# A change to a kernel

A Trainium2 kernel in raw Bass. Each change is traced through the code before it is run; then its result is given, and at the end why.

## The inputs

From the reference program:

~~~python
D_MODEL = 1024
BATCH = 1
SEQ = 512
DEPTH = 1
HGRN_HEADS = 4
HGRN_HEAD_DIM = 128
HGRN_WIDTH = HGRN_HEADS * HGRN_HEAD_DIM
HGRN_CHUNK = 64
FOX_HEADS = 8
FOX_HEAD_DIM = 64
FOX_WIDTH = FOX_HEADS * FOX_HEAD_DIM
FOX_QBLOCK = 128
PEER_HEADS = 8
PEER_DK = 256
PEER_DK_HALF = PEER_DK // 2
N_KEYS = 128
N_EXPERTS = N_KEYS * N_KEYS
PEER_TOPK = 16
PEER_CHUNK = 128
RMS_EPS = 1e-6
_IN_SIZES = (HGRN_WIDTH, HGRN_WIDTH, HGRN_WIDTH, HGRN_WIDTH,
             FOX_WIDTH, FOX_WIDTH, FOX_WIDTH, FOX_HEADS,
             D_MODEL, D_MODEL)
IN_WIDTH = sum(_IN_SIZES)
IN_SPLITS = tuple(int(v) for v in np.cumsum(_IN_SIZES)[:-1])
kernel_name = "hgrn2_fox_gated_peer_block"
_drawn_inputs = setup_inputs
def setup_inputs(seed: int = 0) -> dict:
    key = jax.random.key(seed)
    ks = jax.random.split(key, 16)
    f32 = jnp.float32
    nrm = lambda k, shape, s: jax.random.normal(k, shape, f32) * s
    return {
        "x": nrm(ks[0], (BATCH, SEQ, D_MODEL), 1.0),
        "norm_mix_w": 1.0 + nrm(ks[1], (DEPTH, D_MODEL), 0.02),
        "w_in": nrm(ks[2], (DEPTH, D_MODEL, IN_WIDTH), D_MODEL ** -0.5),
        "hgrn_lb_logits": nrm(ks[3], (DEPTH + 1, HGRN_WIDTH), 0.5),
        "hgrn_norm_w": 1.0 + nrm(ks[4], (DEPTH, HGRN_WIDTH), 0.02),
        "fox_f_bias": 2.0 + nrm(ks[5], (DEPTH, FOX_HEADS), 0.5),
        "w_branch_hgrn": nrm(ks[6], (DEPTH, HGRN_WIDTH, D_MODEL), HGRN_WIDTH ** -0.5),
        "w_branch_fox": nrm(ks[7], (DEPTH, FOX_WIDTH, D_MODEL), FOX_WIDTH ** -0.5),
        "w_out": nrm(ks[8], (DEPTH, D_MODEL, D_MODEL), D_MODEL ** -0.5),
        "norm_ffn_w": 1.0 + nrm(ks[9], (DEPTH, D_MODEL), 0.02),
        "peer_w_q": nrm(ks[10], (DEPTH, D_MODEL, PEER_HEADS * PEER_DK), D_MODEL ** -0.5),
        "peer_sub_keys": nrm(ks[11], (DEPTH, PEER_HEADS, 2, N_KEYS, PEER_DK_HALF), PEER_DK_HALF ** -0.5),
        "peer_u": nrm(ks[12], (DEPTH, N_EXPERTS, D_MODEL), D_MODEL ** -0.5),
        "peer_v": nrm(ks[13], (DEPTH, N_EXPERTS, D_MODEL), 0.5),
        "norm_final_w": 1.0 + nrm(ks[14], (D_MODEL,), 0.02),
    }
def setup_inputs(seed=0):
    import zlib
    import numpy as np
    out = dict(_drawn_inputs(seed))
    spreads = {}
    factors = {'hgrn_norm_w': 3.012, 'norm_final_w': 2.874}
    for name, (base, spread) in spreads.items():
        noise = np.random.default_rng([zlib.crc32(name.encode()), seed]).standard_normal(out[name].shape)
        drawn = base * np.exp(spread * noise) if base else spread * noise
        out[name] = __import__('jax').numpy.asarray(drawn.astype(out[name].dtype))
    for name, factor in factors.items():
        out[name] = (out[name] * factor).astype(out[name].dtype)
    return out
~~~

## The kernel

This version passes the check below. Parts that the changes do not touch are left out, as marked.

~~~python
import concourse.bass as bass
from concourse import mybir
from contextlib import ExitStack
F32 = mybir.dt.float32
F32R = mybir.dt.float32r
BF16 = mybir.dt.bfloat16
U32 = mybir.dt.uint32
ALU = mybir.AluOpType
ACT = mybir.ActivationFunctionType
AX = mybir.AxisListType
P = 128
D = 1024
T = 512
KD = D // P
NT = T // P
HH, HF = 4, 8
DHF = 64
PH = 8
NK = 128
NC = NK
TOPK = 16
EPS = 1e-6
W = KD * P
LOWEST = -3.0e38
RAW, SPL, RING = 4, 8, 4
LEAD = 4
LOAD_LEAD = 7
# ... lines 28 to 42 left out
NQ = PH * 2
U0 = WQ0 + NQ
V0 = U0 + NC
N_UNITS = V0 + NC
# ... lines 47 to 53 left out
TB = 32
QUAD = 4
TS = 3
DT = T - P
S0 = TS * P
TILES = [3, 0, 1, 2]
SLOTS = PH * TOPK
# ... lines 61 to 66 stand in the diff
    lo = 2 * (n - HG_STEP0)
    return [e for e in (lo, lo + 1) if 0 <= e < EV * HH]
def exp_slot(e):
    return ((e // EV) * LEVELS + e % EV) % 3
def spl_slot(n):
    return n % SPL if n < U0 else n % RING
def spl_before(n):
    return max([m for m in range(max(0, n - SPL), n) if spl_slot(m) == spl_slot(n)], default=None)
def build(nc, xT, w_in, norm_mix, lb_logits, hgrn_norm, fox_bias, w_a, w_b, w_out, norm_ffn, w_q, keys,
# ... lines 76 to 81 left out
    def sb(ctx, name, shape, dt=F32):
        return ctx.enter_context(nc.sbuf_tensor(name, shape, dt))
    def sem(name):
        return outer.enter_context(nc.semaphore(name))
    with outer:
        raw = sb(outer, "raw", [P, RAW, W])
        spl_a = sb(outer, "spl_a", [P, 2, RING, W], F32R)
        act = sb(outer, "act", [P, 2, KD, T], F32R)
        ab = sb(outer, "ab", [P, KD, T])
        cst = sb(outer, "cst", [P, 3, P])
        nrm = sb(outer, "nrm", [P, 4, KD])
        ident, ones = cst[:, 0, :], cst[:, 2, :]
        bank = [outer.enter_context(nc.psum_tensor(f"bank{i}", [P, T], F32)) for i in range(6)]
# ... lines 95 to 102 left out
        hi_done, lo_done, unit_used = sem("hi_done"), sem("lo_done"), sem("unit_used")
# ... lines 104 to 117 left out
        def load_unit(sp, n):
            if n >= RAW:
                sp.wait_ge(lo_done, n - RAW + 1)
            s = n % RAW
            if BR0 <= n < WO0:
                c = (n - BR0) * P
                dst = raw[:, s, :].rearrange("p (k c) -> p k c", k=KD)
                sp.dma_start(dst[:, 0:4, :], w_a[:, c:c + P].rearrange("(k p) c -> p k c", p=P)) \
                    .then_inc(unit_loaded[s], 16)
                sp.dma_start(dst[:, 4:8, :], w_b[:, c:c + P].rearrange("(k p) c -> p k c", p=P)) \
                    .then_inc(unit_loaded[s], 16)
            elif n < U0:
                sp.dma_start(raw[:, s, :].rearrange("p (k c) -> p k c", k=KD), unit_source(n)) \
                    .then_inc(unit_loaded[s], 16)
            else:
                sp.dma_start(raw[:, s, :], unit_source(n)).then_inc(unit_loaded[s], 16)
# ... lines 134 to 137 left out
        def split_hi(eng, n):
            s = n % RAW
            eng.wait_ge(unit_loaded[s], 16 * loads_before(n, s))
            if spl_before(n) is not None:
                eng.wait_ge(unit_used, last_step(spl_before(n)) + 1)
            eng.activation(spl(n, 0, slice(0, W)), raw[:, s, :], ACT.Copy).then_inc(hi_done, 1)
        def split_lo(eng, n):
            eng.wait_ge(hi_done, n + 1)
            eng.tensor_tensor(spl(n, 1, slice(0, W)), raw[:, n % RAW, :],
                              spl(n, 0, slice(0, W)).bitcast(F32), ALU.subtract).then_inc(lo_done, 1)
# ... lines 148 to 151 left out
        def unit_product(out, n, src, chunks=None, cols=slice(0, T)):
            for k in range(KD):
                if chunks:
                    chunks[0].wait_ge(chunks[1], k + 1)
                c = slice(k * P, (k + 1) * P)
                ins = passes(out, spl(n, 0, c), spl(n, 1, c), src[:, 0, k, cols], src[:, 1, k, cols],
                             k == 0, k == KD - 1)
            return ins
        ctx = ExitStack()
        with ctx:
# ... lines 162 to 206 left out
            block = ctx.enter_context(nc.Block())
# ... lines 208 to 210 left out
            def _(sp):
# ... lines 212 to 234 left out
            def _(pool):
                pool.memset(ones_row[:, :], 1.0).then_inc(pool_zero, 1)
                pool.memset(s_diag[:, :, :], 0.0).then_inc(pool_zero, 1)
                pool.memset(head_row[:, :, :], 0.0).then_inc(pool_zero, 1)
                pool.memset(negc3[:, :], 0.0).then_inc(pool_zero, 1)
                pool.wait_ge(consts_in, 16)
                pool.tensor_copy(masked[:, :, :], cst[:, 0:2, :]).then_inc(pool_zero, 1)
                pool.wait_ge(mask_in, 16)
                pool.tensor_copy(masks[:, :, :].rearrange("p l t -> p (l t)"), probs[:, 0:8 * P]) \
                    .then_inc(pool_zero, 1)
                for n in range(LEAD):
                    split_lo(pool, n)
                for n in range(N_IN):
                    split_lo(pool, n + LEAD)
# ... lines 249 to 285 left out
            def _(act_e):
                act_e.wait_ge(pool_zero, 1)
                act_e.activation(stat[:, 0, :], ones_row[:, 0:4], ACT.Sqrt)
                for k in range(0, KD, 2):
                    act_e.wait_ge(x_in[k // 2], 16)
                    act_e.activation(kc[:, k, :], late[:, k, :], ACT.Square).then_inc(squares[0], 1)
                split_hi(act_e, 0)
                act_e.wait_ge(mean_ready, 1)
                act_e.activation(lev[:, 1, :], lev[:, 0, :], ACT.Sqrt).then_inc(root_ready, 1)
                for k in range(KD):
                    act_e.wait_ge(xn_ready, k + 1)
                    act_e.activation(act[:, 0, k, :], late[:, k, :], ACT.Copy).then_inc(xn_hi, 1)
# ... lines 298 to 301 left out
                for n in range(N_IN):
                    split_hi(act_e, n + LEAD)
                    pr = bank[n % 2]
                    act_e.wait_ge(unit_used, n + 1)
# ... lines 306 to 311 left out
                    elif n < FV0:
                        act_e.activation(hv[:, n - HI0, :], pr[:, :], ACT.Copy).then_inc(proj_out[n % 2], 1)
                    elif n < FF0:
                        act_e.activation(fv[:, n - FV0, :], pr[:, :], ACT.Copy).then_inc(proj_out[n % 2], 1)
# ... lines 316 to 320 left out
                    elif n < GA0:
                        act_e.activation(fk[:, n - FK0, :], pr[:, :], ACT.Copy).then_inc(proj_out[n % 2], 1)
                    elif n < HG0:
# ... lines 324 to 326 left out
                        act_e.activation(spill[:, g % 2, :], pr[:, :], ACT.Copy).then_inc(proj_out[n % 2], 1)
# ... lines 328 to 346 left out
                    if 0 <= h < 2 * HF:
                        if h % 2 == 0:
                            act_fox_exp(act_e, h // 2)
                        else:
                            for j in range(4):
# ... lines 352 to 354 left out
                                act_e.activation(probs_t[:, PT_OFF[j]:PT_OFF[j] + PT_LEN[j]],
                                                 fox_tr_bank(j), ACT.Copy).then_inc(fx_trout, 1)
                    if n == 34:
                        for h in range(HH):
                            act_e.wait_ge(hg_post, EV * (h + 1))
                            act_e.activation(kk[:, h, :], ab[:, h, :], ACT.Square).then_inc(on_sq, 1)
                    if n == 36:
                        for h in range(HH):
                            act_e.wait_ge(on_mean, h + 1)
                            act_e.activation(cum[:, h, :], cum[:, h, :], ACT.Sqrt).then_inc(on_root, 1)
            @block.vector
            def _(dve):
# ... lines 367 to 466 left out
                for n in range(N_IN):
# ... lines 468 to 528 left out
                    if n == 35:
                        for h in range(HH):
                            dve.wait_ge(on_mm, h + 1)
                            dve.tensor_scalar(cum[:, h, :], bank[2 + h % 2][:, :], 1.0 / P, EPS,
                                              ALU.mult, ALU.add).then_inc(on_mean, 1)
# ... lines 534 to 547 left out
            def _(pe):
# ... lines 549 to 553 left out
                def project(n):
                    pe.wait_ge(lo_done, last_step(n) + 1)
# ... lines 556 to 558 left out
                    if HI0 <= n < FF0:
                        i, s0 = n % 4, (n & ~3) % SPL
                        t = slice(i * P, (i + 1) * P)
                        half = spl_a if s0 < RING else spl_b
# ... lines 563 to 568 left out
                    ins.then_inc(unit_used, 1)
# ... lines 570 to 657 left out
        ctx = ExitStack()
        with ctx:
# ... lines 660 to 682 left out
            block = ctx.enter_context(nc.Block())
# ... lines 684 to 688 left out
            def _(sp):
# ... lines 690 to 715 left out
            def _(pool):
                for n in range(BR0, U0):
                    split_lo(pool, n + LEAD)
            @block.scalar
            def _(act_e):
                for k in range(KD):
                    act_e.activation(abs_[:, 0, k, :], ab[:, k, :], ACT.Copy).then_inc(ab_hi, 1)
                for n in range(BR0, U0):
                    split_hi(act_e, n + LEAD)
                    if n < WO0:
# ... lines 726 to 730 left out
                        act_e.activation(act[:, 0, c, :], mbuf[:, c % 2, :], ACT.Copy).then_inc(m_hi, 1)
                    elif n < WQ0:
# ... lines 733 to 736 left out
                        act_e.activation(sqb[:, c % 2, :], ab[:, c, :], ACT.Square).then_inc(h_sq, 1)
                        act_e.wait_ge(hw_ready, c + 1)
                        act_e.activation(abs_[:, 0, c, :], mbuf[:, c % 2, :], ACT.Copy).then_inc(hw_hi, 1)
                    else:
                        k = n - WQ0
                        if k == 0:
                            act_e.wait_ge(h_mean, 1)
                            act_e.activation(nb[:, 1, :], nb[:, 0, :], ACT.Sqrt).then_inc(h_root, 1)
                        if k < KD:
                            act_e.wait_ge(x2_ready, k + 1)
                            act_e.activation(act[:, 0, k, :], mbuf[:, k % 2, :], ACT.Copy).then_inc(x2_hi, 1)
            @block.vector
            def _(dve):
# ... lines 750 to 753 left out
                for c in range(KD):
                    dve.wait_ge(sg_ready, c + 1)
                    dve.wait_ge(unit_used, BR0 + c + 1)
# ... lines 757 to 766 left out
                for c in range(KD):
                    dve.wait_ge(xres_in[c % 2], 16 * (c // 2 + 1))
                    dve.wait_ge(unit_used, WO0 + c + 1)
# ... lines 770 to 780 left out
                dve.tensor_scalar(nb[:, 0, :], bank[6][:, :], 1.0 / D, EPS, ALU.mult, ALU.add).then_inc(h_mean, 1)
# ... lines 782 to 791 left out
                for j in range(NQ):
                    dve.wait_ge(unit_used, WQ0 + j + 1)
# ... lines 794 to 811 left out
            def _(pe):
                for c in range(KD):
                    n = BR0 + c
                    pe.wait_ge(lo_done, n + 1)
# ... lines 816 to 823 left out
                    ins.then_inc(unit_used, 1)
# ... lines 825 to 828 left out
                for c in range(KD):
                    n = WO0 + c
                    pe.wait_ge(lo_done, n + 1)
                    if c >= 2:
                        pe.wait_ge(h_ready, c - 1)
                    unit_product(bank[4 + c % 2][:, :], n, act, (pe, m_lo) if c == 0 else None) \
                        .then_inc(unit_used, 1)
# ... lines 836 to 848 left out
                def token_rows(k):
                    pe.wait_ge(x2_ready, k + 1)
                    nc.tensor.transpose(x_rows[:, k // 4, k % 4 * P:(k % 4 + 1) * P],
                                        mbuf[:, k % 2, S0:S0 + P], ident).then_inc(x2_tr, 1)
                for j in range(NQ):
                    n = WQ0 + j
                    pe.wait_ge(lo_done, n + 1)
                    if j >= 2:
                        pe.wait_ge(qt_ready, j - 1)
                    unit_product(bank[j % 2][:, :], n, abs_, (pe, hw_lo) if j == 0 else None).then_inc(unit_used, 1)
# ... lines 859 to 871 left out
        rows = sb(outer, "rows", [P, ROWS, D])
        expert = sb(outer, "expert", [P, SLOTS], U32)
        z_row = sb(outer, "z_row", [P, SLOTS])
        g_row = sb(outer, "g_row", [P, SLOTS])
        a_row = sb(outer, "a_row", [P, SLOTS])
        v_rows = v_tab.rearrange("a b d -> (a b) d")
        mix_in = [sem("mix_in0"), sem("mix_in1")]
        gelu_stored = [sem(f"gelu_stored{i}") for i in range(4)]
        expert_ready = sem("expert_ready")
# ... lines 881 to 891 stand in the diff
        def gather(pool, g):
            if g < SLOTS:
                pool.wait_ge(expert_ready, g // (2 * TOPK) + 1)
            if g >= ROWS:
                pool.wait_ge(row_used, g - ROWS + 1)
            s = g % SLOTS
            pool.indirect_dma_start(out=rows[:, g % ROWS, :], out_offset=None,
                                    in_=u_rows[:, :] if g < SLOTS else v_rows,
                                    in_offset=bass.IndirectOffsetOnAxis(ap=expert[:, s:s + 1], axis=0)) \
                .then_inc(row_in[g % ROWS], 16)
        def u_dot(dve, g, x):
            row = rows[:, g % ROWS, :]
            dve.wait_ge(row_in[g % ROWS], 16 * (g // ROWS + 1))
            dve.scalar_tensor_tensor(out=row, in0=row, scalar=1.0, in1=x, op0=ALU.mult, op1=ALU.mult,
                                     accum_out=z_row[:, g:g + 1]).then_inc(row_used, 1)
# ... lines 907 to 929 stand in the diff
            tchain = sem("tchain")
            hot_ready, hotg_ready = sem("hot_ready"), sem("hotg_ready")
            quad_done = sem("quad_done")
            quad_out = sem("quad_out")
            stage_stored = [sem("stage_stored0"), sem("stage_stored1")]
            def small(at):
                return bank[3][:, at:at + 4 * TOPK]
# ... lines 937 to 987 stand in the diff
                    split_lo(pool, U0 + LEAD + j)
# ... lines 989 to 996 stand in the diff
                    n = U0 + j
                    split_hi(act_e, n + LEAD)
                    for i in range(NT):
                        if EXP_AT[i] == j:
                            act_e.wait_ge(tk_shift, i + 1)
                            act_e.activation(slot[:, i % 2, 2, :, :], slot[:, i % 2, 2, :, :], ACT.Exp) \
                                .then_inc(tk_exp, 1)
                    act_e.wait_ge(unit_used, n + 1)
                    if j >= 4:
                        act_e.wait_ge(gelu_stored[j % 4], 16 * (j // 4))
                    act_e.activation(gl[:, j % 4, :], bank[j % 2][:, 0:DT], ACT.Gelu).then_inc(z_free, 1)
                    for q in range(NQUAD):
# ... lines 1009 to 1011 left out
                        act_e.wait_ge(quad_done, q + 1)
                        if at == 0 and b >= 2:
                            act_e.wait_ge(stage_stored[b % 2], 16 * (b // 2))
                        act_e.activation(stage[:, b % 2, :, at:at + QUAD],
                                         bank[4 + q % 2][:, :].rearrange("p (t c) -> p c t", t=QUAD),
                                         ACT.Copy).then_inc(quad_out, 1)
                        if at == TB - QUAD:
                            act_e.wait_ge(quad_out, q + 1)
                            act_e.dma_start(dense_d[b, :, :], stage[:, b % 2, :, :].rearrange("p c t -> p (c t)")) \
                                .then_inc(stage_stored[b % 2], 16)
                    for q in range(NQUAD):
                        if quad_chunk(q) == j + 1:
                            act_e.wait_ge(hot_ready, q + 1)
                            for t in range(QUAD):
                                col = q * QUAD + t
                                ins = act_e.activation(hot[:, q % HOTS, 1, t, :], hot[:, q % HOTS, 1, t, :],
                                                       ACT.Copy, scale=slot_t[:, 2, col:col + 1])
# ... lines 1029 to 1037 stand in the diff
                made = [0, 0]
                def mark(ins):
                    count[0] += 1
                    ins.then_inc(tchain, 1)
                def settle(hold=False):
                    dve.wait_ge(tchain, count[0])
                    if hold:
                        dve.nop(nofuse=True)
                def dots(n):
                    for g in range(made[0], made[0] + n):
                        u_dot(dve, g, x_rows[:, :, :].rearrange("p b t -> p (b t)"))
                    made[0] += n
                def quads(n):
                    for q in range(made[1], made[1] + n):
                        if q >= HOTS:
                            dve.wait_ge(quad_done, q - HOTS + 1)
                        cols = slice(q * QUAD, (q + 1) * QUAD)
                        dve.tensor_tensor(hot[:, q % HOTS, :, :, :],
                                          iota.unsqueeze(1).unsqueeze(1).to_broadcast([P, 2, QUAD, NK]),
                                          slot_t[:, 0:2, cols].unsqueeze(3).to_broadcast([P, 2, QUAD, NK]),
                                          ALU.is_equal).then_inc(hot_ready, 1)
                    made[1] += n
# ... lines 1060 to 1066 left out
                def top16(lists, n, m, x):
                    rest = [knock[:, l * n:(l + 1) * n] for l in range(len(lists))]
                    for values, index, src in lists:
                        ins = dve.max(values[:, 0:8], src)
                    mark(ins)
                    fill(m, x)
                    settle(hold=True)
                    for values, index, src in lists:
                        dve.max_index(index[:, 0:8], values[:, 0:8], src)
                    for (values, index, src), left in zip(lists, rest):
                        ins = dve.match_replace(left, values[:, 0:8], src, LOWEST)
                    mark(ins)
                    fill(m, x + 1)
                    settle(hold=True)
                    for (values, index, src), left in zip(lists, rest):
                        ins = dve.max(values[:, 8:16], left)
                    mark(ins)
                    fill(m, x + 2) if len(lists) == 4 else None
                    settle(hold=True)
                    for (values, index, src), left in zip(lists, rest):
                        ins = dve.max_index(index[:, 8:16], values[:, 8:16], left)
                    mark(ins)
                def retrieve_pair(i, p):
                    m = 4 * i + p
# ... lines 1091 to 1099 stand in the diff
                    mark(dve.tensor_tensor(cand[:, :, :, :],
                                           top_v[:, :, 0, :].unsqueeze(3).to_broadcast([P, 2, TOPK, TOPK]),
                                           top_v[:, :, 1, :].unsqueeze(2).to_broadcast([P, 2, TOPK, TOPK]),
                                           ALU.add))
                    fill(m, 3)
                    settle(hold=True)
                    top16([(pair_v[:, i % 2, h + a, :], pair_i[:, a, :],
                            cand[:, a, :, :].rearrange("p a b -> p (a b)")) for a in range(2)], TOPK * TOPK, m, 4)
# ... lines 1108 to 1128 left out
                def expert_rows(p):
                    h = slice(2 * p, 2 * p + 2)
                    mark(dve.scalar_tensor_tensor(out=expert_f[:, :, :], in0=slot[:, 0, 0, h, :],
                                                  scalar=float(NC), in1=slot[:, 0, 1, h, :],
                                                  op0=ALU.mult, op1=ALU.add))
                    settle()
                    dve.tensor_copy(expert[:, 2 * p * TOPK:(2 * p + 2) * TOPK],
                                    expert_f[:, :, :].rearrange("p h k -> p (h k)")).then_inc(expert_ready, 1)
                def shift(i):
                    dve.tensor_tensor(slot[:, i % 2, 2, :, :], pair_v[:, i % 2, :, :],
                                      pair_v[:, i % 2, :, 0:1].to_broadcast([P, PH, TOPK]), ALU.subtract) \
                        .then_inc(tk_shift, 1)
                def normalise(i):
                    e = slot[:, i % 2, 2, :, :]
                    dve.wait_ge(tk_exp, i + 1)
                    mark(dve.tensor_reduce(gsum[:, 0, :], e, AX.X, ALU.add))
                    settle()
                    mark(dve.reciprocal(gsum[:, 1, :], gsum[:, 0, :]))
                    settle()
                    gates = e if i else g_row[:, :].rearrange("p (h k) -> p h k", h=PH)
                    dve.tensor_tensor(gates, e, gsum[:, 1, :].unsqueeze(2).to_broadcast([P, PH, TOPK]), ALU.mult) \
                        .then_inc(tk_slots, 1)
                def slots_out(i):
                    if i == 0:
                        return
                    dve.wait_ge(tk_tr, i)
                    cols = slice(TILES[i] * P, (TILES[i] + 1) * P)
# ... lines 1156 to 1268 stand in the diff
                        dve.wait_ge(mix_in[half], 32 * (j // 8 + 1))
                    if j >= 2:
                        dve.wait_ge(a_lo, j - 1)
                    dve.tensor_tensor(aw[:, j % 2, :].rearrange("p (b t) -> p b t", t=TB),
                                      gelu_in[:, half, j % 4, :].rearrange("p (b t) -> p b t", t=TB),
# ... lines 1274 to 1280 stand in the diff
                    row = rows[:, g % ROWS, :]
                    dve.wait_ge(row_in[g % ROWS], 16 * (g // ROWS + 1))
                    if s < 2:
                        dve.tensor_scalar(acc[:, s, :], row, a_row[:, s:s + 1], None, ALU.mult) \
                            .then_inc(row_used, 1)
                    else:
                        dve.wait_ge(row_used, g - 1)
# ... lines 1288 to 1297 stand in the diff
                        weight(j + 2)
                    for s in range(min(SLOTS, j * SLOTS // ROW_STEPS), min(SLOTS, (j + 1) * SLOTS // ROW_STEPS)):
                        add_row(SLOTS + s)
                    if j + 2 < NC:
                        weight_lo(j + 2)
                    if V0 + LEAD + j < N_UNITS:
                        split_lo(dve, V0 + LEAD + j)
                for c in range(KD):
                    dve.wait_ge(bank_final, c + 1)
                    dve.tensor_tensor(ab[:, c, :], bank[c][:, :], ab[:, c, :], ALU.add).then_inc(f_h, 1)
                dve.wait_ge(f_ms, 5)
                dve.tensor_scalar(fnb[:, 0, :], bank[0][:, :], 1.0 / D, EPS, ALU.mult, ALU.add).then_inc(f_mean, 1)
                dve.wait_ge(f_root, 1)
                dve.reciprocal(fnb[:, 0, :], fnb[:, 1, :]).then_inc(f_inv, 1)
                dve.wait_ge(f_inv, 1)
                for c in range(KD):
                    dve.scalar_tensor_tensor(out=ab[:, c, :], in0=ab[:, c, :], scalar=nrm[:, 2, c:c + 1],
                                             in1=fnb[:, 0, :], op0=ALU.mult, op1=ALU.mult).then_inc(f_out, 1)
            @block.tensor
            def _(pe):
                def mean_square(i):
                    pe.wait_ge(f_pair if i < 3 else f_sq, i + 1 if i < 3 else i + 4)
# ... lines 1320 to 1332 stand in the diff
                                mean_square(d - 5)
                    if j < NC - 1:
                        ins.then_inc(unit_used, 1)
                    if j == NC - 3:
                        pe.wait_ge(row_used, 2 * SLOTS)
                        for d in range(KD):
                            c = slice(d * P, (d + 1) * P)
                            for half in range(2):
                                nc.tensor.matmul(bank[d][:, S0:S0 + P], acc[:, half, c], ident,
                                                 start=False, stop=False)
                mean_square(3)
                mean_square(4)
# ... lines 1345 to 1387 left out
    build(nc, yT=y, **args)
    r = run_bass_kernel_spmd(nc, [{"in_" + n: a for n, a in arrays.items()}], core_ids=[0])
    return c(np.asarray(r.results[0]["out_yT"]).T)[None]
~~~

## The check

Each version is built for the chip and then run in the instruction-level simulator with its race detector on. The run must end, and the outputs must be finite and agree with the reference within bounds. A version can fail by a data race, a semaphore race, a deadlock, NaN or inf, wrong values, a read of memory that it has not written, or a refusal by the build. The simulator fills memory that was never written with NaN and refuses most reads of bytes that still belong to an earlier tile. The race detector takes semaphore waits and drains, with what follows from them, as order. Queue order serves between TensorE's matmuls and transposes, except in the row-tile case below; on another engine it does not order a compute instruction's write after an earlier compute instruction's read, whatever the distance. It also counts as data races, when nothing orders them, two engines on one PSUM bank and 32-partition quadrant, reads included; two matmuls from different row tiles of one tiling mode into one bank and quadrant; and two Pool instructions in which different Q7 cores both read or both write the same 16 partitions, the cores being counted from each operand's start partition. A wait on an engine's compute instruction covers its earlier compute instructions. Most reads of SBUF or PSUM bytes last written under another tensor's name are refused, padding included.

## Change 1, to the kernel above

~~~diff
--- before.py
+++ after.py
@@ -61,6 +61,8 @@
 ROWS = 6
 NQUAD = DT // QUAD
 HOTS = 4
+PAIRS = 3
+AWS = 3
 def exp_events(e):
     return (e // EV) * 8 + min(e % EV, 7) + (1 if e % EV > EV_OFFX else 0)
 def hgrn_slots(n):
@@ -881,11 +883,15 @@
         row_in = [sem(f"row_in{i}") for i in range(ROWS)]
         row_used = sem("row_used")
         z_gelu, a_ready = sem("z_gelu"), sem("a_ready")
-        def mix(sp, part_no):
+        def mix_gates(sp, part_no):
             half = part_no % 2
             sp.dma_start(gates_in[:, half, :, :, :].rearrange("p b c t -> p b (c t)"),
                          dense_d[:, :, part_no * (4 * TB):(part_no + 1) * (4 * TB)].rearrange("b p x -> p b x")) \
                 .then_inc(mix_in[half], 16)
+        def mix_gelu(sp, part_no):
+            half = part_no % 2
+            for s in range(4):
+                sp.wait_ge(gelu_stored[s], 16 * (part_no + 1))
             sp.dma_start(gelu_in[:, half, :, :],
                          gelu_d[part_no * 4:part_no * 4 + 4, :, :].rearrange("c p t -> p c t")) \
                 .then_inc(mix_in[half], 16)
@@ -907,23 +913,31 @@
         ctx = ExitStack()
         with ctx:
             gl = sb(ctx, "gl", [P, 4, DT])
-            knock = sb(ctx, "knock", [P, 4 * NK])
-            cand = sb(ctx, "cand", [P, 2, TOPK, TOPK])
+            fpair = gl[:, :, :].rearrange("p g t -> p (g t)").rearrange("p (i t) -> p i t", i=3)
+            lists = sb(ctx, "lists", [P, 8 * NK])
+            knock = lists[:, 0:4 * NK]
+            cand = lists[:, 4 * NK:8 * NK].rearrange("p (h a b) -> p h a b", h=2, a=TOPK)
+            pick = lists[:, :].rearrange("p (l a b) -> p l a b", l=4, a=TOPK)
             top_v = sb(ctx, "top_v", [P, 2, 2, TOPK])
             top_i = sb(ctx, "top_i", [P, 2, 2, TOPK], U32)
             pair_v = sb(ctx, "pair_v", [P, 2, PH, TOPK])
             pair_i = sb(ctx, "pair_i", [P, 2, TOPK], U32)
             rank_f = sb(ctx, "rank_f", [P, 2, 2, TOPK])
-            pick = sb(ctx, "pick", [P, 4, TOPK, TOPK])
             slot = sb(ctx, "slot", [P, 2, 3, PH, TOPK])
             gsum = sb(ctx, "gsum", [P, 2, PH])
             expert_f = sb(ctx, "expert_f", [P, 2, TOPK])
             slot_t = sb(ctx, "slot_t", [P, 3, DT])
             iota_f = sb(ctx, "iota_f", [P, P])
-            scb = sb(ctx, "scb", [P, 4, 2, 2, NK])
+            scb = sb(ctx, "scb", [P, PAIRS, 2, 2, NK])
+            aw = scb[:, :, :, :, :].rearrange("p m h s k -> p (m h s k)")[:, 0:2 * DT].rearrange("p (j t) -> p j t", j=2)
             hot = sb(ctx, "hot", [P, HOTS, 2, QUAD, NK])
+            hot_words = hot[:, :, :, :, :].rearrange("p q s t k -> p (q s t k)")
+            acc = hot_words[:, 0:2 * D].rearrange("p (h d) -> p h d", h=2)
+            fnb = hot_words[:, 2 * D:2 * D + 2 * T].rearrange("p (h t) -> p h t", h=2)
+            fsq = raw[:, :, :].rearrange("p r w -> p (r w)").rearrange("p (k t) -> p k t", k=KD)
+            aws = sb(ctx, "aws", [P, 2, AWS, DT], F32R)
             iota_in, iota_ready = sem("iota_in"), sem("iota_ready")
-            sc_loaded = [sem(f"sc_loaded{i}") for i in range(4)]
+            sc_loaded = [sem(f"sc_loaded{i}") for i in range(PAIRS)]
             heads_read = sem("heads_read")
             z_free = sem("z_free")
             tk_shift, tk_exp, tk_slots, tk_tr = sem("tk_shift"), sem("tk_exp"), sem("tk_slots"), sem("tk_tr")
@@ -937,51 +951,69 @@
             iota = bank[3][:, 0:P]
             rank = small(P).bitcast(U32).rearrange("p (a s k) -> p a s k", a=2, s=2)
             key_f = small(P + 4 * TOPK).rearrange("p (a s k) -> p a s k", a=2, s=2)
-            SCORES_AT = [0, 0, 0, 0, 12, 17, 22, 27, 33, 38, 44, 49, 55, 61, 67, 73]
-            EXP_AT = [24, 46, 69, 91]
-            SLOTS_AT = [None, 48, 72, 91]
-            GATHER_AT = [7, 7, 8, 8, 9, 10, 12, 13, 14, 15, 17, 18, 19, 20, 21, 22, 23, 25, 25, 26, 27, 28, 29, 30,
-                         31, 31, 33, 33, 34, 35, 36, 37, 38, 39, 40, 41, 41, 42, 44, 45, 45, 47, 48, 48, 50, 51,
-                         52, 53, 55, 55, 57, 58, 59, 60, 61, 62, 63, 65, 66, 67, 68, 69, 71, 72, 73, 74, 75, 76,
-                         78, 78, 80, 81, 82, 83, 84, 85, 86, 87, 88, 89, 90, 91, 91, 91, 92, 92, 95, 95, 96, 96,
-                         97, 97, 98, 98, 99, 99, 100, 100, 101, 101, 103, 103, 105, 105, 106, 106, 108, 108, 110,
-                         110, 111, 111, 113, 113, 114, 114, 116, 116, 117, 117, 118, 118, 118, 118, 119, 119, 119,
-                         119, 121, 121, 123, 123, 124, 124]
-            MIX_AT = 121
-            PAIR_DOTS = [0, 3, 4, 4, 6, 6, 6, 6, 6, 5, 5, 5, 5, 5, 5, 5]
+            GATES_MIX_AT, GELU_MIX_AT = [119, 122], [120, 123]
+            SCORES_AT = [0, 0, 0, 8, 14, 19, 24, 30, 35, 41, 46, 52, 58, 64, 70, 76]
+            EXP_AT = [22, 45, 67, 89]
+            SLOTS_AT = [None, 47, 70, 89]
+            GATHER_AT = [6, 6, 6, 7, 8, 8, 10, 11, 13, 14, 15, 16, 17, 18, 20, 21, 22, 23, 24, 25, 26, 27, 28, 28,
+                         29, 30, 31, 32, 33, 34, 35, 36, 37, 38, 39, 39, 40, 42, 42, 43, 45, 46, 47, 48, 49, 50,
+                         52, 54, 55, 56, 58, 59, 60, 62, 63, 65, 66, 67, 69, 70, 72, 73, 75, 76, 77, 79, 80, 81,
+                         82, 83, 84, 85, 87, 88, 88, 88, 89, 89, 90, 91, 91, 92, 92, 93, 94, 94, 95, 95, 96, 97,
+                         97, 98, 98, 99, 100, 100, 101, 101, 102, 103, 103, 104, 104, 105, 106, 106, 107, 107, 108,
+                         109, 109, 110, 110, 111, 112, 112, 113, 113, 114, 114, 115, 115, 116, 117, 117, 118, 118,
+                         119, 121, 121, 122, 123, 123, 124]
+            PAIR_DOTS = [0, 2, 4, 4, 6, 6, 6, 6, 6, 4, 4, 4, 4, 4, 4, 4]
             PAIR_QUADS = [0, 0, 0, 0, 0, 0, 0, 0, 0, 8, 8, 8, 8, 8, 8, 8]
             PIECES = 8
             def quad_chunk(q):
                 if q < 32:
-                    return 52 + 22 * q // 32
-                return 75 + 17 * (q - 32) // 32 if q < 64 else 93 + 3 * (q - 64) // 4
+                    return 51 + 22 * q // 32
+                return 73 + 17 * (q - 32) // 32 if q < 64 else 91 + 3 * (q - 64) // 4
+            a_mult, a_hi, a_lo = sem("a_mult"), sem("a_hi"), sem("a_lo")
+            bank_final = sem("bank_final")
+            f_h, f_sq, f_ms, f_mean, f_root, f_inv, f_out, stored = (
+                sem("f_h"), sem("f_sq"), sem("f_ms"), sem("f_mean"), sem("f_root"), sem("f_inv"),
+                sem("f_out"), sem("stored"))
+            f_pair = sem("f_pair")
+            ROW_STEPS = 122
             block = ctx.enter_context(nc.Block())
             @block.sync
             def _(sp):
                 def scores(m):
-                    if m >= 4:
-                        sp.wait_ge(heads_read, m - 3)
-                    sp.dma_start(scb[:, m % 4, :, :, :].rearrange("p h s k -> p (h s) k"),
+                    if m >= PAIRS:
+                        sp.wait_ge(heads_read, m - PAIRS + 1)
+                    sp.dma_start(scb[:, m % PAIRS, :, :, :].rearrange("p h s k -> p (h s) k"),
                                  scores_d[TILES[m // 4], :, 4 * (m % 4):4 * (m % 4) + 4, :]) \
-                        .then_inc(sc_loaded[m % 4], 16)
+                        .then_inc(sc_loaded[m % PAIRS], 16)
                 for s in range(2):
                     sp.wait_ge(sc_stored[s], 16 * (NQ // 2))
                 scores(0)
                 sp.dma_start(iota_f[:, :], c_iota).then_inc(iota_in, 16)
-                for m in range(1, 4):
+                for m in range(1, PAIRS):
                     scores(m)
-                for j in range(NC):
-                    for m in range(4, 16):
+                for j in range(2 * NC):
+                    for m in range(PAIRS, 16):
                         if SCORES_AT[m] == j:
                             scores(m)
-                    if j == MIX_AT:
+                    if j == GATES_MIX_AT[0]:
                         for half in range(2):
                             sp.wait_ge(stage_stored[half], 16 * (DT // TB // 2))
-                        for s in range(4):
-                            sp.wait_ge(gelu_stored[s], 16 * 2)
-                        mix(sp, 0)
-                        mix(sp, 1)
-                    load_unit(sp, U0 + LOAD_LEAD + j)
+                    for part_no in range(2):
+                        if GATES_MIX_AT[part_no] == j:
+                            mix_gates(sp, part_no)
+                        if GELU_MIX_AT[part_no] == j:
+                            mix_gelu(sp, part_no)
+                    if U0 + LOAD_LEAD + j < N_UNITS:
+                        load_unit(sp, U0 + LOAD_LEAD + j)
+                    part_no = (j - NC) // 4 + 2
+                    if j >= NC and j % 4 == 2 and part_no < NC // 4:
+                        sp.wait_ge(a_mult, 4 * (part_no - 2) + 4)
+                        mix_gates(sp, part_no)
+                        mix_gelu(sp, part_no)
+                for c in range(KD):
+                    sp.wait_ge(f_out, c + 1)
+                    sp.dma_start(yT[c * P:(c + 1) * P, :], ab[:, c, :]).then_inc(stored, 16)
+                sp.wait_ge(stored, 16 * KD)
             @block.gpsimd
             def _(pool):
                 for j in range(NC):
@@ -989,8 +1021,19 @@
                     for g in range(len(GATHER_AT)):
                         if GATHER_AT[g] == j:
                             gather(pool, g)
+                for g in range(len(GATHER_AT), 2 * SLOTS):
+                    gather(pool, g)
+                for i in range(3):
+                    pool.wait_ge(f_sq, 2 * i + 2)
+                    pool.tensor_tensor(fpair[:, i, :], fsq[:, 2 * i, :], fsq[:, 2 * i + 1, :], ALU.add) \
+                        .then_inc(f_pair, 1)
             @block.scalar
             def _(act_e):
+                def weight_hi(j):
+                    act_e.wait_ge(a_mult, j + 1)
+                    if j >= AWS:
+                        act_e.wait_ge(unit_used, V0 + j - AWS + 1)
+                    act_e.activation(aws[:, 0, j % AWS, :], aw[:, j % 2, :], ACT.Copy).then_inc(a_hi, 1)
                 act_e.wait_ge(iota_in, 16)
                 act_e.activation(iota, iota_f[:, :], ACT.Copy).then_inc(iota_ready, 1)
                 for j in range(NC):
@@ -1029,9 +1072,22 @@
                             ins.then_inc(hotg_ready, 1)
                     act_e.wait_ge(z_free, j + 1)
                     act_e.dma_start(gelu_d[j, :, :], gl[:, j % 4, :]).then_inc(gelu_stored[j % 4], 16)
-                    if j == NC - 2:
+                    if j == NC - 3:
                         act_e.wait_ge(row_used, SLOTS)
                         act_e.activation(a_row[:, :], z_row[:, :], ACT.Gelu).then_inc(z_gelu, 1)
+                    if j == NC - 2:
+                        weight_hi(0)
+                        weight_hi(1)
+                for j in range(NC):
+                    if j + 2 < NC:
+                        weight_hi(j + 2)
+                    if V0 + LEAD + j < N_UNITS:
+                        split_hi(act_e, V0 + LEAD + j)
+                for c in range(KD):
+                    act_e.wait_ge(f_h, c + 1)
+                    act_e.activation(fsq[:, c, :], ab[:, c, :], ACT.Square).then_inc(f_sq, 1)
+                act_e.wait_ge(f_mean, 1)
+                act_e.activation(fnb[:, 1, :], fnb[:, 0, :], ACT.Sqrt).then_inc(f_root, 1)
             @block.vector
             def _(dve):
                 count = [0]
@@ -1091,9 +1147,9 @@
                     h = 2 * p
                     out = slot[:, i % 2, :, :, :]
                     ranks = iota[:, 0:TOPK].unsqueeze(1).unsqueeze(1).to_broadcast([P, 4, TOPK, TOPK])
-                    dve.wait_ge(sc_loaded[m % 4], 16 * (m // 4 + 1))
+                    dve.wait_ge(sc_loaded[m % PAIRS], 16 * (m // PAIRS + 1))
                     dve.nop(nofuse=True)
-                    top16([(top_v[:, a, side, :], top_i[:, a, side, :], scb[:, m % 4, a, side, :])
+                    top16([(top_v[:, a, side, :], top_i[:, a, side, :], scb[:, m % PAIRS, a, side, :])
                            for a in range(2) for side in range(2)], NK, m, 0)
                     settle()
                     dve.tensor_copy(key_f[:, :, :, :], top_i[:, :, :, :]).then_inc(heads_read, 1)
@@ -1156,113 +1212,6 @@
                     mark(dve.tensor_copy(slot_t[:, :, cols],
                                          bank[2][:, 0:3 * P].rearrange("p (a t) -> p a t", a=3)))
                     settle()
-                dve.wait_ge(iota_ready, 1)
-                for i in range(NT):
-                    for p in range(PH // 2):
-                        if i and p == 1:
-                            slots_out(i - 1)
-                        retrieve_pair(i, p)
-                        if i == 0:
-                            expert_rows(p)
-                    shift(i)
-                quads(8)
-                dots(2)
-                normalise(NT - 1)
-                dots(2)
-                slots_out(NT - 1)
-                for _ in range(16):
-                    quads(2)
-                    dots(2)
-                dots(SLOTS - made[0])
-                assert made == [SLOTS, NQUAD], made
-                dve.wait_ge(z_gelu, 1)
-                dve.tensor_tensor(a_row[:, :], a_row[:, :], g_row[:, :], ALU.mult) \
-                    .then_inc(a_ready, 1)
-            @block.tensor
-            def _(pe):
-                for j in range(NC):
-                    n = U0 + j
-                    pe.wait_ge(lo_done, n + 1)
-                    if j >= 2:
-                        pe.wait_ge(z_free, j - 1)
-                    unit_product(bank[j % 2][:, 0:DT], n, act, cols=slice(0, DT)).then_inc(unit_used, 1)
-                    for q in range(NQUAD):
-                        if quad_chunk(q) != j:
-                            continue
-                        pe.wait_ge(hotg_ready, q + 1)
-                        if q >= 2:
-                            pe.wait_ge(quad_out, q - 1)
-                        for t in range(QUAD):
-                            ins = nc.tensor.matmul(bank[4 + q % 2][:, t * P:(t + 1) * P], hot[:, q % HOTS, 0, t, :],
-                                                   hot[:, q % HOTS, 1, t, :], start=True, stop=True)
-                        ins.then_inc(quad_done, 1)
-                    for i in range(1, NT):
-                        if SLOTS_AT[i] == j:
-                            pe.wait_ge(tk_slots, i + 1)
-                            for a in range(3):
-                                ins = nc.tensor.transpose(bank[2][:, a * P:(a + 1) * P],
-                                                          slot[:, i % 2, a, :, :].rearrange("p h k -> p (h k)"), ident)
-                            ins.then_inc(tk_tr, 1)
-        ctx = ExitStack()
-        with ctx:
-            fnb = sb(ctx, "fnb", [P, 2, T])
-            fpair = sb(ctx, "fpair", [P, 3, T])
-            fsq = raw[:, :, :].rearrange("p r w -> p (r w)").rearrange("p (k t) -> p k t", k=KD)
-            aw = sb(ctx, "aw", [P, 2, DT])
-            aws = sb(ctx, "aws", [P, 2, 4, DT], F32R)
-            acc = sb(ctx, "acc", [P, 2, D])
-            a_mult, a_hi, a_lo = sem("a_mult"), sem("a_hi"), sem("a_lo")
-            bank_final = sem("bank_final")
-            f_h, f_sq, f_ms, f_mean, f_root, f_inv, f_out, stored = (
-                sem("f_h"), sem("f_sq"), sem("f_ms"), sem("f_mean"), sem("f_root"), sem("f_inv"),
-                sem("f_out"), sem("stored"))
-            f_pair = sem("f_pair")
-            ROW_STEPS = 122
-            block = ctx.enter_context(nc.Block())
-            @block.sync
-            def _(sp):
-                for s in range(4):
-                    sp.wait_ge(gelu_stored[s], 16 * (NC // 4))
-                for j in range(NC):
-                    n = V0 + LOAD_LEAD + j
-                    if n < N_UNITS:
-                        load_unit(sp, n)
-                    if j % 4 == 2 and j // 4 + 2 < NC // 4:
-                        sp.wait_ge(a_mult, j + 2)
-                        mix(sp, j // 4 + 2)
-                for c in range(KD):
-                    sp.wait_ge(f_out, c + 1)
-                    sp.dma_start(yT[c * P:(c + 1) * P, :], ab[:, c, :]).then_inc(stored, 16)
-                sp.wait_ge(stored, 16 * KD)
-            @block.gpsimd
-            def _(pool):
-                for g in range(len(GATHER_AT), 2 * SLOTS):
-                    gather(pool, g)
-                for i in range(3):
-                    pool.wait_ge(f_sq, 2 * i + 2)
-                    pool.tensor_tensor(fpair[:, i, :], fsq[:, 2 * i, :], fsq[:, 2 * i + 1, :], ALU.add) \
-                        .then_inc(f_pair, 1)
-            @block.scalar
-            def _(act_e):
-                def weight_hi(j):
-                    act_e.wait_ge(a_mult, j + 1)
-                    if j >= 4:
-                        act_e.wait_ge(unit_used, V0 + j - 3)
-                    act_e.activation(aws[:, 0, j % 4, :], aw[:, j % 2, :], ACT.Copy).then_inc(a_hi, 1)
-                weight_hi(0)
-                weight_hi(1)
-                for j in range(NC):
-                    if j + 2 < NC:
-                        weight_hi(j + 2)
-                    if V0 + LEAD + j < N_UNITS:
-                        split_hi(act_e, V0 + LEAD + j)
-                for c in range(KD):
-                    act_e.wait_ge(f_h, c + 1)
-                    act_e.activation(fsq[:, c, :], ab[:, c, :], ACT.Square).then_inc(f_sq, 1)
-                act_e.wait_ge(f_mean, 1)
-                act_e.activation(fnb[:, 1, :], fnb[:, 0, :], ACT.Sqrt).then_inc(f_root, 1)
-            @block.vector
-            def _(dve):
                 def weight(j):
                     half = j // 4 % 2
                     if j % 4 == 0:
@@ -1274,7 +1223,7 @@
                                       gates_in[:, half, :, j % 4, :], ALU.mult).then_inc(a_mult, 1)
                 def weight_lo(j):
                     dve.wait_ge(a_hi, j + 1)
-                    dve.tensor_tensor(aws[:, 1, j % 4, :], aw[:, j % 2, :], aws[:, 0, j % 4, :].bitcast(F32),
+                    dve.tensor_tensor(aws[:, 1, j % AWS, :], aw[:, j % 2, :], aws[:, 0, j % AWS, :].bitcast(F32),
                                       ALU.subtract).then_inc(a_lo, 1)
                 def add_row(g):
                     s = g - SLOTS
@@ -1288,10 +1237,32 @@
                         dve.scalar_tensor_tensor(out=acc[:, s % 2, :], in0=row, scalar=a_row[:, s:s + 1],
                                                  in1=acc[:, s % 2, :], op0=ALU.mult, op1=ALU.add) \
                             .then_inc(row_used, 1)
+                dve.wait_ge(iota_ready, 1)
+                for i in range(NT):
+                    for p in range(PH // 2):
+                        if i and p == 1:
+                            slots_out(i - 1)
+                        retrieve_pair(i, p)
+                        if i == 0:
+                            expert_rows(p)
+                    shift(i)
+                quads(8)
+                dots(4)
+                normalise(NT - 1)
+                dots(2)
+                slots_out(NT - 1)
+                for step in range(16):
+                    quads(2)
+                    dots(2 + step % 2)
+                dots(SLOTS - made[0])
+                assert made == [SLOTS, NQUAD], made
                 weight(0)
                 weight(1)
                 weight_lo(0)
                 weight_lo(1)
+                dve.wait_ge(z_gelu, 1)
+                dve.tensor_tensor(a_row[:, :], a_row[:, :], g_row[:, :], ALU.mult) \
+                    .then_inc(a_ready, 1)
                 dve.wait_ge(a_ready, 1)
                 for j in range(NC):
                     if j + 2 < NC:
@@ -1320,13 +1291,41 @@
                     x = fpair[:, i, :] if i < 3 else fsq[:, i + 3, :]
                     nc.tensor.matmul(bank[0][:, :], ones, x, start=i == 0, stop=i == 4).then_inc(f_ms, 1)
                 for j in range(NC):
+                    n = U0 + j
+                    pe.wait_ge(lo_done, n + 1)
+                    if j >= 2:
+                        pe.wait_ge(z_free, j - 1)
+                    unit_product(bank[j % 2][:, 0:DT], n, act, cols=slice(0, DT)).then_inc(unit_used, 1)
+                    for q in range(NQUAD):
+                        if quad_chunk(q) != j:
+                            continue
+                        pe.wait_ge(hotg_ready, q + 1)
+                        if q >= 2:
+                            pe.wait_ge(quad_out, q - 1)
+                        for t in range(QUAD):
+                            ins = nc.tensor.matmul(bank[4 + q % 2][:, t * P:(t + 1) * P], hot[:, q % HOTS, 0, t, :],
+                                                   hot[:, q % HOTS, 1, t, :], start=True, stop=True)
+                        ins.then_inc(quad_done, 1)
+                    for i in range(1, NT):
+                        if SLOTS_AT[i] == j:
+                            pe.wait_ge(tk_slots, i + 1)
+                            for a in range(3):
+                                ins = nc.tensor.transpose(bank[2][:, a * P:(a + 1) * P],
+                                                          slot[:, i % 2, a, :, :].rearrange("p h k -> p (h k)"), ident)
+                            ins.then_inc(tk_tr, 1)
+                for j in range(NC):
                     n = V0 + j
                     pe.wait_ge(lo_done, n + 1)
                     pe.wait_ge(a_lo, j + 1)
-                    for d in range(KD):
+                    if j == 0:
+                        pe.wait_ge(quad_out, NQUAD)
+                        pe.wait_ge(row_used, SLOTS)
+                    for d in (2, 3, 4, 5, 6, 7, 0, 1) if j == 0 else range(KD):
+                        if j == 0 and d < 2:
+                            pe.wait_ge(z_free, NC - 1 + d)
                         c = slice(d * P, (d + 1) * P)
                         ins = passes(bank[d][:, 0:DT], spl(n, 0, c), spl(n, 1, c),
-                                     aws[:, 0, j % 4, :], aws[:, 1, j % 4, :], j == 0, j == NC - 1)
+                                     aws[:, 0, j % AWS, :], aws[:, 1, j % AWS, :], j == 0, j == NC - 1)
                         if j == NC - 1:
                             ins.then_inc(bank_final, 1)
                             if d >= 5:
~~~

### Trace

1. Hunks in order.
 - Constants `PAIRS = 3` and `AWS = 3`.
 - `mix` is split into `mix_gates` and `mix_gelu`; the latter waits on `gelu_stored`.
 - Aliases: `fpair` in `gl`; `knock`/`cand`/`pick` in `lists`; `aw` in `scb`; `acc`/`fnb` in `hot`. `aws` gets 3 slots and `scb` 3.
 - New schedule tables. `a_*`, `f_*` and `bank_final` move up.
 - SP runs `range(2 * NC)`. Pool, Act, DVE and PE each run the V phase right after the U phase. The second `nc.Block()` is gone, and its implied join with it.
 - Act: `z_gelu` moves to j = 125 and `weight_hi(0/1)` to 126. PE: new waits at V step 0.

2. Are the aliases legal in size? `gl` holds 4·384 = 1536 words = 3·512. `lists` holds 1024 words: `knock` 0..511, `cand` 512..1023, `pick` 4·256 = 1024. `scb` is 3·512 = 1536, and `aw` takes 768. `hot` is 4·1024 = 4096: `acc` takes 0..2047, `fnb` 2048..3071. All are views of one tensor, so names agree.

3. `pick` over `knock` and `cand`: a DVE write after DVE reads needs a wait. `top16` ends with `mark(ins)` on the last `max_index`. The lines that first write `pick` are left out, but they consume those indices, so a settle is expected there. In the next pair, `max` is marked and `settle(hold=True)` waits on it before `match_replace` writes `knock`; that wait covers the earlier reads of `pick`.

4. `scb` slots: load m ≥ 3 waits `heads_read >= m - 2`, that is, pair m-3 read. Pair 15 waits `sc_loaded[0] >= 96`, the sixth load of slot 0 (m = 0, 3, 6, 9, 12, 15). `aw` is written after pair 15 has settled. Ordered.

5. Counts. Dots: `PAIR_DOTS` sums to 68, then 4 + 2, then 8·2 + 8·3 = 40, giving 114; the last 14 make 128. Quads: 7·8 = 56, +8, +32 = 96 = `NQUAD`. The assert holds.

6. Deadlock in the schedule?
 - SP at j = 76 needs `heads_read` 13, pair 12: at most dots to 55 (gather at 65) and quad 27 done (chunk 69). Satisfied.
 - `EXP_AT[3]` = 89 needs pair 15: gather 67 at 81, quad 51 at chunk 83. Satisfied.
 - Act at 90 waits for quad 64, which follows dot 73 (gather at 88) and `slots_out(3)` (PE at 89).
 - The last loop trip makes quads 94 and 95 after 111 dots: gather 110 at 109, while Act waits at 112.
 - `gather(117)` at 113 needs dot 111, which follows quad 91 at chunk 111. No cycle.

7. Transition deadlock: Act 125 waits `row_used` 128; the last U gather, 127, is at 119. Act 126 waits `a_mult` 2, which needs `mix_in[0]` 32, issued by SP at 119 and 120. `weight(0)` and `weight(1)` need no `a_lo`. No cycle here either.

8. `acc` over `hot`: PE reads quads 92 and 93 from those slots. The last `quads` wait is only `quad_done >= 92`, so does anything cover 93 and 94? Act waits `quad_done >= q + 1` for every q up to 95 (chunk 114) before it copies; the exact step is left out, but PE reaches chunk 114 before Act's 125. `z_gelu` comes later on Act and `dve.wait_ge(z_gelu, 1)` carries it; independently, the `mix_in` wait follows all `stage_stored`. Closed.

9. PSUM at V step 0: banks 4 and 5 wait `quad_out` 96. Banks 2 and 3 wait `row_used` 128, after DVE's last `slots_out` and `quads`. Banks 0 and 1 wait `z_free` 127 and 128, the Gelu reads of j = 126 (bank 0) and 127 (bank 1). Ordered.

10. `aws` ring: `weight_hi(j)` waits `unit_used >= V0 + j - 2`, so PE step j-3 has finished with the slot. `fpair` over `gl`: the last gelu store is waited for by `mix_gelu(31)`, and through `mix_in`, `a_mult` and `bank_final` it precedes `f_sq`. Closed.

11. The removed join also separated two incrementers of `lo_done`. Pool runs `split_lo(pool, U0 + LEAD + j)` for j to 127, so units up to V0+3. DVE then runs `split_lo(dve, V0 + LEAD + j)` from unit V0+4. Both do `.then_inc(lo_done, 1)`. Is Pool's V0+3 ordered before DVE's V0+4?

12. DVE's split of V0+4 waits `hi_done >= V0 + 5`, given by Act's `split_hi(V0+4)`. That waits for its load and for `unit_used` of V0, its ring predecessor. The load waits `lo_done >= V0 + 1`. PE's V step 0 also waits only `lo_done >= V0 + 1`. So every path reaches only Pool's split of V0, at Pool j = 124.

13. Other routes from Pool to DVE: DVE trip 0 adds `SLOTS // 122` = 1 row, `add_row(128)`, whose gather is at Pool j = 121, before 124. `weight(2)` needs the part 0 mix and `a_lo` 1, which is DVE's own. `z_gelu` and `a_ready` involve Act and DVE. Pool's j = 125, 126 and 127 splits (V0+1, V0+2, V0+3) are thus ordered with nothing on DVE. Both sides wait on Act's `hi_done`, which orders neither against the other.

14. Consequence: after V0, the count V0+2 may come from Pool's split of V0+1 or from DVE's split of V0+4. PE step 1 waits `lo_done >= V0 + 2`, and SP's `load_unit(V0+5)` waits the same value before it overwrites the raw slot of V0+1. A late Pool would let PE read an unwritten low half. The Trainium skill's architecture page says engines run in parallel and synchronize only through semaphores; the usual lead of Pool is no order.

15. Other shared semaphores: `row_used`, `a_mult` and `a_lo` are DVE's alone, `hi_done` Act's. `mix_in` gets two DMAs per part and is waited for at 32 multiples; part 2 starts only after `a_mult` 4. `gelu_stored[s]` is reused only after the previous store was waited for. None of these repeats the fault.

16. Weighing: the SBUF total cannot be formed from the printed lines. Growth of the first of the two scopes is `aws` +9 KiB against −4 KiB for `lists` and −2 KiB for `scb`. The values would most likely be right in ordinary timing, but `lo_done` has two unordered incrementers in every schedule. The detector should report that as a semaphore race, ahead of the data race on the split buffers that follows from it.

Verdict before the run: it fails with a semaphore race (chance of passing: 14 in 100).

### Result

The version failed with a semaphore race.

~~~text
SemaphoreRace: DVE (I-11114) increments semaphore 105:lo_done from 209 to 210 and is not ordered after SP (I-5200)'s wait for it >= 207, which can be met by Pool (I-6583) (incremented it to 207) and also by this update: on hardware the wait may pass after either.
~~~

## Trying a fix

Steps 11 to 14 found it: `lo_done` 207 is Pool's split of V0+1 and 209 to 210 DVE's of V0+4, if V0 is 205. DVE must follow Pool's last increment, V0 + LEAD; one wait before DVE's first split covers every later one.

~~~diff
--- before.py
+++ after.py
@@ -1273,4 +1273,6 @@
                         weight_lo(j + 2)
                     if V0 + LEAD + j < N_UNITS:
+                        if j == 0:
+                            dve.wait_ge(lo_done, V0 + LEAD)
                         split_lo(dve, V0 + LEAD + j)
                 for c in range(KD):
~~~

Only Pool can supply `lo_done` up to V0 + LEAD, so all DVE increments follow those that the earlier waits counted. Pool's last splits need Act's j = 127 and gather 133 needs `row_used` 128; both precede the new wait without needing anything after it, so no deadlock arises. The build already accepted the space. The remaining risk is a hidden race over the aliases in `hot`, `gl` or `lists`, partly set by left-out lines. Chance of passing: 83 in 100.

The patched version passed the check.

The run confirms the ordering and shows no deadlock, space fault or second race in this check; the patched version was not run on a chip. The wait cures the fault. It gives up DVE's freedom to begin `V0+4` before Pool has finished `V0+3`. A wait before `split_hi(V0+4)` on Act would be another place for it (not run), since DVE waits on `hi_done`. The try's "DVE must follow Pool's last increment" is stricter than the rule: an order after the waits that count Pool's splits would be safe too. That `V0` is 205 remains an inference, because the line that sets `WQ0` is left out.

## Why change 1 failed

For a wait for at least a count, an increment that it did not count is safe when ordered after that wait, or after the increments that it counted; the message shows one ordered after neither. Before the change, the boundary at the `nc.Block()` that the change removes kept DVE's splits behind all of Pool's.

A chip could be harmed (not run): with Pool late, SP could overwrite a raw slot before Pool reads it, or PE could read an unwritten low half.

The trace in hindsight. Steps 11 to 14 decided it; step 14 even named the wait of the message, "SP's `load_unit(V0+5)`".

Step 13 is too wide in "ordered with nothing on DVE". Pool's `f_pair` additions come after its last split, PE's `mean_square` waits for them, and DVE waits for `f_ms` 5. That comes after DVE's last split, too late for the split of `V0+4` in trip 0, so the finding stands.

Steps 3 and 8 rest partly on left-out lines. The patched version settles, for this check, the aliasing, bank, deadlock and space doubts. The data race that steps 14 and 16 add is gone there too, since DVE cannot increment before Pool's last increment.

To carry over. When two blocks are merged and a counting semaphore passes from one incrementing engine to another, check that the second engine's first increment is ordered after the first engine's last one, not just after some earlier count.
